# Up projection of the conv FFN: the staging tiles for PSUM copies are shared by the two token halves of a feature block

A Trainium2 kernel in Tile, reviewed for correctness before it was run.

## The reference

~~~python
import jax
import jax.numpy as jnp
from jax import lax
import numpy as np
D_MODEL = 1024
BATCH = 1
SEQ = 1024
DEPTH = 2
N_META = 16
NORM_EPS = 1e-6
SSM_D_INNER = 2 * D_MODEL
SSM_HEAD_DIM = 64
SSM_HEADS = SSM_D_INNER // SSM_HEAD_DIM
SSM_GROUPS = 4
SSM_HEADS_PER_GROUP = SSM_HEADS // SSM_GROUPS
SSM_STATE = 128
SSM_CONV = 4
SSM_CHUNK = 256
SSM_CONV_DIM = SSM_D_INNER + 2 * SSM_GROUPS * SSM_STATE
SSM_IN_DIM = SSM_D_INNER + SSM_CONV_DIM + SSM_HEADS
SB_HEAD_DIM = 64
SB_HEADS = D_MODEL // SB_HEAD_DIM
SB_WIDTH = SB_HEADS * SB_HEAD_DIM
SB_Q_BLOCK = 128
D_FF = 256 * ((8 * D_MODEL // 3 + 255) // 256)
FFN_CONV = 3
kernel_name = 'hybrid_ssd_stickbreaking_yoco'
def _rmsnorm(x, g):
    x32 = x.astype(jnp.float32)
    y = x32 * lax.rsqrt(jnp.mean(x32 * x32, axis=-1, keepdims=True) + NORM_EPS)
    return (y * g.astype(jnp.float32)).astype(x.dtype)
def _causal_dwconv(x, w, bias):
    width = w.shape[0]
    L = x.shape[1]
    xp = jnp.pad(x, ((0, 0), (width - 1, 0), (0, 0)))
    y = xp[:, 0:L] * w[0] + bias
    for k in range(1, width):
        y = y + xp[:, k:k + L] * w[k]
    return y
def _ssd_mixer(u, w_in, conv_w, conv_b, dt_bias, a_log, d_skip, gate_g, w_out):
    b, L, _ = u.shape
    G, E, P, N, Q = SSM_GROUPS, SSM_HEADS_PER_GROUP, SSM_HEAD_DIM, SSM_STATE, SSM_CHUNK
    f32 = jnp.float32
    z, xbc, dt_raw = jnp.split(u @ w_in, [SSM_D_INNER, SSM_D_INNER + SSM_CONV_DIM], axis=-1)
    xbc = jax.nn.silu(_causal_dwconv(xbc, conv_w, conv_b))
    xs, b_in, c_in = jnp.split(xbc, [SSM_D_INNER, SSM_D_INNER + G * N], axis=-1)
    dt = jax.nn.softplus(dt_raw.astype(f32) + dt_bias.astype(f32))
    a = -jnp.exp(a_log.astype(f32))
    pf = (-N_META) % Q
    pe = (-(pf + L)) % Q
    nc = (pf + L + pe) // Q
    def to_chunks(t, tail):
        return jnp.pad(t, ((0, 0), (pf, pe), (0, 0))).reshape((b, nc, Q) + tail)
    x_c = to_chunks(xs, (G, E, P)).astype(f32)
    b_c = to_chunks(b_in, (G, N)).astype(f32)
    c_c = to_chunks(c_in, (G, N)).astype(f32)
    dt_c = to_chunks(dt, (G, E))
    xdt = x_c * dt_c[..., None]
    a_cs = jnp.cumsum(jnp.transpose(dt_c * a.reshape(G, E), (0, 3, 4, 1, 2)), axis=-1)
    causal = jnp.tril(jnp.ones((Q, Q), dtype=bool))
    decay_in = jnp.exp(jnp.where(causal, a_cs[..., :, None] - a_cs[..., None, :], -jnp.inf))
    cb = jnp.einsum('bclgn,bcsgn->bgcls', c_c, b_c)
    y_diag = jnp.einsum('bgcls,bgecls,bcsgep->bclgep', cb, decay_in, xdt)
    decay_to_end = jnp.exp(a_cs[..., -1:] - a_cs)
    chunk_states = jnp.einsum('bclgn,bgecl,bclgep->cbgepn', b_c, decay_to_end, xdt)
    chunk_decay = jnp.moveaxis(jnp.exp(a_cs[..., -1]), -1, 0)
    def step(state, inp):
        s_new, d = inp
        return state * d[..., None, None] + s_new, state
    _, prev_states = lax.scan(step, jnp.zeros((b, G, E, P, N), f32), (chunk_states, chunk_decay))
    y_off = jnp.einsum('bclgn,cbgepn,bgecl->bclgep', c_c, prev_states, jnp.exp(a_cs))
    y = (y_diag + y_off).reshape(b, nc * Q, SSM_D_INNER)[:, pf:pf + L]
    y = y + (xs.reshape(b, L, SSM_HEADS, P).astype(f32) * d_skip.astype(f32)[:, None]).reshape(b, L, SSM_D_INNER)
    hg = (y * jax.nn.silu(z.astype(f32))).reshape(b, L, G, SSM_D_INNER // G)
    hg = hg * lax.rsqrt(jnp.mean(hg * hg, axis=-1, keepdims=True) + NORM_EPS)
    hg = hg.reshape(b, L, SSM_D_INNER) * gate_g.astype(f32)
    return hg.astype(u.dtype) @ w_out
def _stick_breaking_attention(q, k, v):
    b, L, H, Dh = q.shape
    lp = -(-L // SB_Q_BLOCK) * SB_Q_BLOCK
    pad = ((0, 0), (0, lp - L), (0, 0), (0, 0))
    q, k, v = jnp.pad(q, pad), jnp.pad(k, pad), jnp.pad(v, pad)
    scale = Dh ** -0.5
    outs = []
    for i in range(lp // SB_Q_BLOCK):
        t0, t1 = i * SB_Q_BLOCK, (i + 1) * SB_Q_BLOCK
        logits = jnp.einsum('bthd,bshd->bhts', q[:, t0:t1], k[:, :t1]).astype(jnp.float32) * scale
        t_idx = t0 + jnp.arange(SB_Q_BLOCK)[:, None]
        s_idx = jnp.arange(t1)[None, :]
        visible = s_idx < t_idx
        log_keep = jnp.where(visible, jax.nn.log_sigmoid(-logits), 0.0)
        later = lax.cumsum(log_keep, axis=3, reverse=True) - log_keep
        log_w = jnp.where(visible, jax.nn.log_sigmoid(logits) + later, -jnp.inf)
        w = jnp.exp(log_w).astype(v.dtype)
        outs.append(jnp.einsum('bhts,bshd->bthd', w, v[:, :t1]))
    return jnp.concatenate(outs, axis=1)[:, :L]
def _conv_ffn(u, w_up, conv_w, conv_b, w_down):
    h = _causal_dwconv(u @ w_up, conv_w, conv_b)
    g, val = jnp.split(h, 2, axis=-1)
    return (jax.nn.silu(g) * val) @ w_down
def setup_inputs(seed: int = 0) -> dict:
    key = jax.random.key(seed)
    ks = jax.random.split(key, 32)
    n_a = DEPTH // 2
    n_b = DEPTH - n_a
    f32 = jnp.float32
    def nrm(k, shape, scale):
        return jax.random.normal(k, shape, f32) * scale
    def gain(k, shape):
        return 1.0 + 0.02 * jax.random.normal(k, shape, f32)
    dt0 = jnp.exp(jax.random.uniform(ks[6], (n_a, SSM_HEADS), f32, np.log(1e-3), np.log(1e-1)))
    dt_bias = dt0 + jnp.log(-jnp.expm1(-dt0))
    return {
        'x': jax.random.normal(ks[0], (BATCH, SEQ, D_MODEL), f32),
        'meta_tokens': nrm(ks[1], (N_META, D_MODEL), 1.0),
        'ssd_norm': gain(ks[2], (n_a, D_MODEL)),
        'ssd_w_in': nrm(ks[3], (n_a, D_MODEL, SSM_IN_DIM), D_MODEL ** -0.5),
        'ssd_conv_w': nrm(ks[4], (n_a, SSM_CONV, SSM_CONV_DIM), SSM_CONV ** -0.5),
        'ssd_conv_b': nrm(ks[5], (n_a, SSM_CONV_DIM), 0.02),
        'ssd_dt_bias': dt_bias,
        'ssd_a_log': jnp.log(jax.random.uniform(ks[7], (n_a, SSM_HEADS), f32, 1.0, 16.0)),
        'ssd_d_skip': jax.random.uniform(ks[8], (n_a, SSM_HEADS), f32, 0.5, 1.5),
        'ssd_gate_norm': gain(ks[9], (n_a, SSM_D_INNER)),
        'ssd_w_out': nrm(ks[10], (n_a, SSM_D_INNER, D_MODEL), SSM_D_INNER ** -0.5),
        'kv_norm': gain(ks[11], (D_MODEL,)),
        'w_kv': nrm(ks[12], (D_MODEL, 2 * SB_WIDTH), D_MODEL ** -0.5),
        'sb_norm': gain(ks[13], (n_b, D_MODEL)),
        'sb_w_q': nrm(ks[14], (n_b, D_MODEL, SB_WIDTH), D_MODEL ** -0.5),
        'sb_w_o': nrm(ks[15], (n_b, SB_WIDTH, D_MODEL), SB_WIDTH ** -0.5),
        'ffn_norm': gain(ks[16], (DEPTH, D_MODEL)),
        'ffn_w_up': nrm(ks[17], (DEPTH, D_MODEL, 2 * D_FF), D_MODEL ** -0.5),
        'ffn_conv_w': nrm(ks[18], (DEPTH, FFN_CONV, 2 * D_FF), FFN_CONV ** -0.5),
        'ffn_conv_b': nrm(ks[19], (DEPTH, 2 * D_FF), 0.02),
        'ffn_w_down': nrm(ks[20], (DEPTH, D_FF, D_MODEL), D_FF ** -0.5),
        'final_norm': gain(ks[21], (D_MODEL,)),
    }
def reference(x, meta_tokens, ssd_norm, ssd_w_in, ssd_conv_w, ssd_conv_b, ssd_dt_bias, ssd_a_log,
              ssd_d_skip, ssd_gate_norm, ssd_w_out, kv_norm, w_kv, sb_norm, sb_w_q, sb_w_o,
              ffn_norm, ffn_w_up, ffn_conv_w, ffn_conv_b, ffn_w_down, final_norm):
    b = x.shape[0]
    n_a = DEPTH // 2
    h = jnp.concatenate([jnp.broadcast_to(meta_tokens[None], (b, N_META, D_MODEL)).astype(x.dtype), x], axis=1)
    L = h.shape[1]
    k_shared = None
    v_shared = None
    for layer in range(DEPTH):
        if layer < n_a:
            h = h + _ssd_mixer(_rmsnorm(h, ssd_norm[layer]), ssd_w_in[layer], ssd_conv_w[layer],
                               ssd_conv_b[layer], ssd_dt_bias[layer], ssd_a_log[layer],
                               ssd_d_skip[layer], ssd_gate_norm[layer], ssd_w_out[layer])
        else:
            if layer == n_a:
                kv = _rmsnorm(h, kv_norm) @ w_kv
                k_shared, v_shared = jnp.split(kv.reshape(b, L, 2, SB_HEADS, SB_HEAD_DIM), 2, axis=2)
                k_shared, v_shared = k_shared[:, :, 0], v_shared[:, :, 0]
            j = layer - n_a
            q = (_rmsnorm(h, sb_norm[j]) @ sb_w_q[j]).reshape(b, L, SB_HEADS, SB_HEAD_DIM)
            o = _stick_breaking_attention(q, k_shared, v_shared).reshape(b, L, SB_WIDTH)
            h = h + o @ sb_w_o[j]
        h = h + _conv_ffn(_rmsnorm(h, ffn_norm[layer]), ffn_w_up[layer], ffn_conv_w[layer],
                          ffn_conv_b[layer], ffn_w_down[layer])
    return _rmsnorm(h, final_norm)[:, N_META:]
_drawn_inputs = setup_inputs
def setup_inputs(seed=0):
    import zlib
    import numpy as np
    out = dict(_drawn_inputs(seed))
    spreads = {}
    factors = {'ssd_gate_norm': 3.409,
     'kv_norm': 6.223,
     'sb_norm': 8.0,
     'ffn_norm': 3.678,
     'ffn_conv_b': 3.706,
     'final_norm': 2.754}
    for name, (base, spread) in spreads.items():
        noise = np.random.default_rng([zlib.crc32(name.encode()), seed]).standard_normal(out[name].shape)
        drawn = base * np.exp(spread * noise) if base else spread * noise
        out[name] = jnp.asarray(drawn.astype(out[name].dtype))
    for name, factor in factors.items():
        out[name] = (out[name] * factor).astype(out[name].dtype)
    return out
~~~

## The kernel before

This version passed the check below.

Parts that the change does not touch are left out, as marked.

~~~python
from contextlib import ExitStack
from itertools import chain, cycle
import concourse.bass as bass
import concourse.tile as tile
from concourse import mybir
from concourse._compat import with_exitstack
F32 = mybir.dt.float32
F32R = mybir.dt.float32r
AF = mybir.ActivationFunctionType
ALU = mybir.AluOpType
P = 128
D = 1024
KD = D // P
META = 16
SEQ = 1024
L = META + SEQ
EPS = 1e-6
CB = 116
CH = [(c * CB, min(CB, L - c * CB)) for c in range(9)]
TT = [(0, 348), (348, 348), (696, 344)]
TW = 352
QW = 1056
HALO = 4
NQ = 28
NFT = 12
FNS = (260, 256)
HB = 2
FW = 264
ORG = META - HB
GROUPS = 4
GH = 8
HEADS = GROUPS * GH
DI = 2048
ST = 128
FF = 2816
KF = FF // P
PAIRS = 8
SMB, LGB = 3, 2
DT0 = 0
LAG = 2
EARLY = 2
PACE = (2, 2, 2, 2, 1, 2, 2, 2, 1), (2, 2, 2, 2, 2, 2, 8, 5, 5), (2, 2, 2, 2, 2, 2, 8, 5, 5), (2, 2, 2, 2, 2, 2, 3, 3, 3)
NW = 8
SUMS = ((6, 1), (3, 6), (7, 6), (3, 5), (5, 7)), ((4, 7), (2, 1))
ORD = ((0, 0), (1, 0), (0, 1), (1, 1), (0, 2), (1, 2))
XC = [(c * P, min(P, L - c * P)) for c in range(9)]
XG = [(0, 3 * P), (3 * P, 3 * P), (6 * P, L - 6 * P)]
XB, SQD = 9, (1, 4, 7)
SCALE = 0.125
_PAR = {}
# ... lines 51 to 58 left out
NPAR = _n
class Trunk:
    def __init__(self, ctx, tc, a):
        self.tc, self.nc, self.a = tc, tc.nc, a
        nc = self.nc
        self.cp = ctx.enter_context(tc.tile_pool(name="cp", bufs=1))
        self.qp = ctx.enter_context(tc.tile_pool(name="qp", bufs=NQ))
        self.tmps = ctx.enter_context(tc.tile_pool(name="up", bufs=8))
        self.wp = ctx.enter_context(tc.tile_pool(name="wp", bufs=3))
        self.sp = ctx.enter_context(tc.tile_pool(name="sp", bufs=SMB, space=bass.MemoryType.PSUM))
        self.dp = ctx.enter_context(tc.tile_pool(name="dp", bufs=1, space=bass.MemoryType.DRAM))
# ... lines 70 to 76 left out
    def Q(self, s, dt=F32):
        return self.qp.tile([P, QW], dt, tag="Q", name=self.nm(s))
    def tmp(self, s):
        return self.tmps.tile([P, TW], F32, tag="U", name=self.nm(s))
    def mm(self, s="mm"):
        return self.lp.tile([P, 512], F32, tag="mm", name=self.nm(s), bufs=2)
    def sm(self, s="sm"):
        return self.sp.tile([P, 512], F32, tag="sm", name=self.nm(s))
    def lg(self, s="lg"):
        return self.lp.tile([P, 512], F32, tag="lg", name=self.nm(s), bufs=LGB)
    def banks(self):
        return self.tc.tile_pool(name=self.nm("lp"), bufs=1, space=bass.MemoryType.PSUM)
    def ex(self, s="ex"):
        return self.sp.tile([P, 512], F32, tag="ex", name=self.nm(s), bufs=1)
    def small(self, s):
        return self.cp.tile([P, 4], F32, tag=s, name=self.nm(s), bufs=4)
# ... lines 93 to 95 left out
    def consts(self):
        nc, cp = self.nc, self.cp
        self.params = cp.tile([P, NPAR], F32, tag="params", name="params")
        nc.gpsimd.dma_start(self.params, self.a["params"])
        self.ident = cp.tile([P, P], F32, tag="ident", name="ident")
# ... lines 101 to 103 left out
        self.fold = cp.tile([P, HEADS], F32, tag="fold", name="fold")
# ... lines 105 to 107 left out
        self.one = cp.tile([P, 1], F32, tag="one", name="one")
        nc.vector.memset(self.one, 1.0)
        self.ones = cp.tile([P, P], F32, tag="ones", name="ones")
        nc.vector.memset(self.ones, 1.0)
        self.eps = cp.tile([P, 1], F32, tag="eps", name="eps")
        nc.vector.memset(self.eps, EPS)
        self.less_gain = cp.tile([P, 2 * KD], F32, tag="less_gain", name="less_gain")
        nc.vector.tensor_scalar(self.less_gain, self.par("ffn_norm0", 0, 2 * KD), -1.0, None, op0=ALU.mult)
        self.zero = cp.tile([P, HALO], F32, tag="zero", name="zero")
        nc.vector.memset(self.zero, 0.0)
        self.past = cp.tile([P, CB], F32, tag="past", name="past")
# ... lines 119 to 121 left out
    def load_w(self, src, n, gain=None, pool=None, tags=("wh", "wl")):
        nc = self.nc
        pool = pool or self.wp
        w32 = self.wp.tile([P, 1024], F32, tag="w32", name=self.nm("w32"))
        nc.sync.dma_start(w32[:, :n], src)
        if gain is not None:
            v = w32[:, :n].rearrange("p (k c) -> p k c", k=KD)
            g = gain.unsqueeze(2).to_broadcast([P, KD, n // KD])
            nc.gpsimd.tensor_tensor(v, v, g, op=ALU.mult)
        wh = pool.tile([P, 1024], F32R, tag=tags[0], name=self.nm("wh"))
        wl = pool.tile([P, 1024], F32R, tag=tags[1], name=self.nm("wl"))
# ... lines 133 to 199 left out
    def norm(self, h, j, u):
        s0, n = TT[j]
        if u is None:
            u = [(self.Q("uh", F32R), self.Q("ul", F32R)) for _ in range(KD)] + [self.rp.tile([P, QW], F32, tag="r", name=self.nm("r"))]
# ... lines 204 to 244 left out
    def load_x(self, pool, mx):
        nc, a = self.nc, self.a
        H = HEADS
        ss = self.cp.tile([P, 9], F32, tag="ss0", name="ss0")
        nc.vector.memset(ss, 1.0)
        wdt = self.wp.tile([P, 1024], F32, tag="w32", name="wdt")
        self.ln_exp()
        d = self.dp.tile([KD, P, L], F32, tag="h0_d", name="h0_d")
        r9 = mx.tile([P, 3, 3], F32, tag="r9", name="r9")
        rx = mx.tile([P, 9], F32, tag="rx", name="rx")
        dt = []
        xs = []
        for c, (t0, n) in enumerate(XC):
            xt = pool.tile([P, D], F32, tag="x", name=self.nm("x"), bufs=XB)
# ... lines 259 to 278 left out
        def stream(j):
            g0, gn = XG[j]
            s0, nn = TT[j]
            for c in range(3 * j, 3 * j + 3):
                n = XC[c][1]
                t = self.wp.tile([P, D], F32, tag="wl", name=self.nm("junk"))
# ... lines 285 to 317 left out
        rd = self.dp.tile([9, P], F32, tag="r_d", name="r_d")
# ... lines 319 to 339 left out
    def dt_path(self, parts, r9, cp):
        nc, a = self.nc, self.a
        H, C = HEADS, 9 * HEADS
        heads = cp.tile([P, 2, H], F32, tag="heads", name="heads")
# ... lines 344 to 347 left out
        G = 3 * H
# ... lines 349 to 353 left out
        self.cols = cp.tile([P, 3, 9, H], F32, tag="cols", name="cols")
        R = slice(0, CB), slice(0, C)
# ... lines 356 to 384 left out
        self.cd = cp.tile([P, 9, H], F32, tag="cd", name="cd")
# ... lines 386 to 389 left out
        self.acs_d = self.dp.tile([9, H, CB], F32, tag="acs_d", name="acs_d")
        self.ea_d = self.dp.tile([9, H, CB], F32, tag="ea_d", name="ea_d")
# ... lines 392 to 411 left out
    def in_group(self, u, g, out, pool):
        def block(col, cv, i):
            row = []
            src, tile = self.in_block(u, col, cv, row)
            def first(w, j):
                if j == 0:
                    out[i] = pool.tile([P, L], F32, tag="row", name=self.nm("row"), bufs=1) if i == 4 and g % 2 == 0 else self.Q("xbc")
                    row.append(out[i])
                tile(w, j)
            return src, first
        return [block(2 * DI + g * P, 16 + g, 4), block(2 * DI + (GROUPS + g) * P, 20 + g, 5)] + [
            block(DI + (4 * g + q) * P, 4 * g + q, q) for q in range(4)]
    def gate_group(self, u, g, x, acc, later):
        nc = self.nc
        tt = nc.vector.tensor_tensor
        def block(q):
            def tile(w, j):
                s0, n = TT[j]
# ... lines 430 to 448 left out
            return self.a["w_in"][4 * g + q], tile
        return [block(q) for q in range(4)]
    def gate_norm(self, g, x, acc, j):
        s0, n = TT[j]
# ... lines 453 to 505 left out
    def ssd_decays(self, g, ct, c, pool):
# ... lines 507 to 510 left out
        dk = pool.tile([P, GH * CB], F32, tag="D", name=self.nm("D"))
# ... lines 512 to 515 left out
        if c:
            ce = pool.tile([P, GH * CB], F32, tag="E", name=self.nm("E"), bufs=2)
# ... lines 518 to 528 left out
    def ssd_front(self, g, x, bt, ct, c, dk, pool):
# ... lines 530 to 541 left out
        cbm = pool.tile([P, CB], F32, tag="cbm", name=self.nm("cbm"), bufs=2)
        tt(cbm[:n, :n], pcb[:n, :n], self.past[:n, :n], op=ALU.mult)
        xdt = pool.tile([P, GH, 64], F32, tag="xdt", name=self.nm("xdt"), bufs=2)
# ... lines 545 to 547 left out
        if c < 8:
            pb = self.sm("pb")
            nc.tensor.transpose(pb[:n, :P], bt[:, t0:e], self.ident)
            bk = pool.tile([P, P], F32, tag="bk", name=self.nm("bk"), bufs=2)
            nc.scalar.activation(bk[:n], pb[:n, :P], AF.Copy)
            xde = pool.tile([P, GH, 64], F32, tag="xde", name=self.nm("xde"), bufs=2)
            tt(xde[:n], xdt[:n], self.cols[:n, 2, cc, h0 : h0 + GH].unsqueeze(2).to_broadcast([n, GH, 64]), op=ALU.mult)
        return xdt, xde, bk
    def ssd_back(self, g, x, c, dk, ce, xdt, xde, bk, state, pool):
# ... lines 557 to 562 left out
        if c < 8:
            ps = self.lg("S")
            nc.tensor.matmul(ps, bk[:n], xde[:n].rearrange("p h d -> p (h d)"), start=True, stop=True)
            new = pool.tile([P, GH, 64], F32, tag="state", name=self.nm("state"), bufs=2)
# ... lines 567 to 583 left out
    def mixer(self, mx):
        with self.tc.tile_pool(name="start", bufs=3) as pool:
            hd, u, *dt = self.load_x(pool, mx)
            dt = self.dt_path(*dt, mx)
        with self.tc.tile_pool(name="ssd", bufs=3) as pool:
# ... lines 589 to 597 left out
            def gate(g):
# ... lines 599 to 602 left out
                def spill(q):
                    if q == 0:
                        yd[g] = self.dp.tile([4, P, L], F32, tag=f"y{g}_d", name=f"y{g}_d")
# ... lines 606 to 634 left out
            E = mybir.EngineType
# ... lines 636 to 693 left out
    def last_weights(self, src, pool):
        out = []
        for i in range(KD // 2):
            w32 = self.wp.tile([P, 1024], F32, tag="w32", name=self.nm("w32"))
            self.nc.sync.dma_start(w32.rearrange("p (r c) -> p r c", r=4), src[:, :, 2 * P * i : 2 * P * (i + 1)].rearrange("r p c -> p r c"))
            if i == 2:
                wh, wl = (self.wp.tile([P, 1024], F32R, tag=t, name=self.nm(t)) for t in ("wh", "wl"))
# ... lines 701 to 707 left out
    def enter_ffn(self, layer, h, last, w0, pool):
        nc, F = self.nc, FNS[layer]
        r = self.rp.tile([P, QW], F32, tag="r", name=self.nm("r"))
        edges = [0] + [HB + F * j for j in range(1, 5)]
        if layer == 0:
            edges[0] = HB
            nc.gpsimd.tensor_copy(r[:, :HB], self.zero[:, :HB])
        tiles = [(x, y - x) for x, y in zip(edges, edges[1:])]
        d = self.dp.tile([KD, P, 4 * F], F32, tag=f"hm{layer}", name=f"hm{layer}")
        banks = cycle((self.mm, self.lg, self.ex, self.mm, self.lg))
        ms = {}
        def quarter(j, work=iter(()), pulls=()):
            ws, ops, off = last[j // 2]
            i0 = 4 - len(ops)
            o, n = tiles[j]
            ms[j] = self.sm("ms")
            group = (KD, 2, 1, 1)[j]
            for f in range(KD):
                self.accumulate(h, f, o, n, lambda i, f: tuple(w[:, i0 + i] for w in ws[f]), ops, off, next(banks))
                q = self.tmp("sq")[:, :n]
                nc.scalar.activation(q, h[f][:, o : o + n], AF.Square)
                if f % group:
                    nc.vector.tensor_tensor(total, total, q, op=ALU.add)
                else:
                    total = q
                if f % group == group - 1:
                    nc.tensor.matmul(ms[j][:, :n], self.ones, total, start=f < group, stop=f == KD - 1, skip_group_check=True)
                for _ in range(pulls[f] if pulls else 0):
                    next(work, None)
            factors(j)
            store(j)
        def factors(j):
            o, n = tiles[j]
            c = r[:, o : o + n]
            b, ps = self.tmp("y")[:, :n], ms.pop(j)[:, :n]
            if j == 0:
                self.ln_exp()
            nc.scalar.activation(c, ps, AF.Ln, scale=1.0 / D, bias=self.eps)
            nc.scalar.activation(c, c, AF.Exp, scale=-0.5)
            nc.scalar.activation(b, c, AF.Square, scale=(0.5 / D) ** 0.5)
            stt = nc.vector.scalar_tensor_tensor
            stt(b, ps, EPS * D, b, op0=ALU.add, op1=ALU.mult)
            stt(c, b, 1.5, c, op0=ALU.subtract, op1=ALU.mult)
        def rest():
            forms.append(form_tiles())
            yield from self.forms(h, r, 1, layer, forms[1][1:], pool)
        def form_tiles():
            wide = [(self.Q("bh", F32R), self.Q("bl", F32R)) for _ in range(KD // 4)]
            for x in wide[1]:
                nc.gpsimd.memset(x.bitcast(F32)[:, HB + 2 * F : 2 * FW], 0.0)
            own = {i: (self.Q("bh", F32R), self.Q("bl", F32R)) for i in (0, 2, 3, 4, 6)}
            out = {i: [tuple(x[:, k * FW : k * FW + HB + F] for x in own[i]) for k in range(KD // 2)] for i in own}
            both = [tuple(x[:, k % 2 * 2 * FW : k % 2 * 2 * FW + HB + 2 * F] for x in wide[k // 2]) for k in range(KD // 2)]
            out[1] = [tuple(x[:, : HB + F] for x in hl) for hl in both]
            out[5] = [tuple(x[:, F :] for x in hl) for hl in both]
            two = lambda x, q: x[:, 2 * q * FW : 2 * (q + 1) * FW].rearrange("p (k c) -> p k c", k=2)[:, :, : HB + F]
            pairs = {i: [tuple(two(x, q) for x in own[i]) for q in range(KD // 4)] for i in (2, 3, 4, 6)}
            return out, out, both, pairs
        def store(j):
            for k in range(KD):
                nc.sync.dma_start(d[k, :, F * j : F * (j + 1)], h[k][:, HB + F * j : HB + F * (j + 1)])
        forms = [form_tiles()]
        w0 = self.up_weights(layer, 0, pool, w0)
        quarter(0)
        work = chain(self.forms(h, r, 0, layer, forms[0][1:], pool), self.scaled_tile(h, r, 2, layer))
        for j, pulls in ((1, (0, 0, 1, 1, 1, 1, 1, 1)), (2, (1, 1, 2, 2, 1, 2, 1, 2)), (3, (2,) * KD)):
            quarter(j, work, pulls)
        for _ in work:
            pass
        return d, w0, forms, rest()
    def scaled_tile(self, h, r, j, layer):
        F = FNS[layer]
        c = slice(F * j + HB * (j > 0), F * (j + 1) + HB)
        for k in range(KD):
            self.nc.vector.scalar_tensor_tensor(h[k][:, c], h[k][:, c], self.less_gain[:, KD * layer + k : KD * layer + k + 1], r[:, c], op0=ALU.mult, op1=ALU.mult)
            yield
    def ft(self, pool, s="ft"):
        return pool.tile([P, 2 * FW], F32, tag="ft", name=self.nm(s), bufs=NFT // 2)
    def forms(self, h, r, t, layer, tiles, pool):
        nc, F = self.nc, FNS[layer]
        N, N2 = HB + F, HB + 2 * F
        tt = nc.vector.tensor_tensor
        out, both, pairs = tiles
        s = slice(2 * F * t, 2 * F * t + N2)
        half = range(KD // 2)
        def parts(hl, x):
            nc.scalar.activation(hl[0], x, AF.Copy)
            tt(hl[1], x, hl[0].bitcast(F32), op=ALU.subtract)
        wide = {}
        def less(i, k, x, y):
            if k % 2 == 0:
                wide[i, k // 2] = self.ft(pool).rearrange("p (k c) -> p k c", k=2)[:, :, :N]
            z = wide[i, k // 2][:, k % 2]
            tt(z, x, y, op=ALU.subtract)
            return z
        def both_parts(i, q):
            parts(pairs[i][q], wide[i, q])
        b1, b2 = ([h[k + x][:, s] for k in half] for x in (0, KD // 2))
        b11, b12, b21, b22 = ([x[:, c] for x in b] for b in (b1, b2) for c in (slice(0, N), slice(F, N2)))
        t1, t2, t3, t4 = ({} for _ in range(4))
        if t == 0:
            scaled = self.scaled_tile(h, r, 0, layer)
            for k in half:
                next(scaled)
                parts(out[0][k], b11[k])
                yield
            for k in half:
                next(scaled)
                parts([x[:, :N] for x in both[k]], b21[k])
                yield
        else:
            for k in half:
                parts(out[0][k], b11[k])
                yield
        scaled = self.scaled_tile(h, r, 2 * t + 1, layer)
        for k in half:
            next(scaled)
            t1[k] = less(3, k, b12[k], b11[k])
            yield
        for k in half:
            next(scaled)
            t2[k] = less(2, k, b22[k], t1[k])
            if k % 2:
                both_parts(2, k // 2)
            yield
        for k in half:
            if k % 2 == 0:
                both_parts(3, k // 2)
            t3[k] = less(4, k, b22[k], b12[k])
            yield
        for k in half:
            c = slice(0 if t else N, N2)
            parts([x[:, c] for x in both[k]], b2[k][:, c])
            t4[k] = less(6, k, b21[k], t2[k])
            if k % 2:
                yield
        for i in (4, 6):
            for q in range(KD // 4):
                both_parts(i, q)
                yield
    def up_parts(self, t, n, own, b, pool):
        p, tags = (pool, ("fh", "fl")) if own else (self.wp, ("wh", "wl"))
        hi, lo = (p.tile([P, 1024], F32R, tag=tag, name=self.nm(tag)) for tag in tags)
        self.nc.scalar.activation(hi[:, :n], t, AF.Copy)
        (self.nc.vector if b < 2 else self.nc.gpsimd).tensor_tensor(lo[:, :n], t, hi[:, :n].bitcast(F32), op=ALU.subtract)
        return hi, lo
    def up_raw(self, layer, b):
        out = [self.wp.tile([P, 1024], F32, tag="w32", name=self.nm("w32")) for _ in range(2)]
        for t, i in zip(out, (b, KF + b)):
            self.nc.sync.dma_start(t, self.a["w_up"][layer, i])
        return out
    def up_sums(self, b, g, v, pool):
        H = D // 2
        tt = (self.nc.vector if b < 2 else self.nc.gpsimd).tensor_tensor
        x, y = (pool.tile([P, QW], F32, tag="x32", name=self.nm("x32"), bufs=2) for _ in range(2))
        tt(x[:, :H], v[:, :H], v[:, H:], op=ALU.add)
        tt(x[:, H:D], x[:, :H], g[:, :H], op=ALU.subtract)
        f2 = self.up_parts(x[:, :D], D, True, b, pool)
        tt(y[:, :H], g[:, :H], v[:, :H], op=ALU.subtract)
        tt(y[:, H:D], g[:, H:], x[:, H:D], op=ALU.subtract)
        return f2, self.up_parts(y[:, :D], D, True, b, pool)
    def up_weights(self, layer, b, pool, sums=None):
        H = D // 2
        g, v = self.up_raw(layer, b)
        f1 = self.up_parts(g, D, False, b, pool)
        f2, f3 = sums or self.up_sums(b, g, v, pool)
        f4 = self.up_parts(v[:, H:], H, False, b, pool)
        return [(*f1, 0), (*f1, H), (*f2, H), (*f2, 0), (*f3, 0), (*f3, H), (*f4, 0)]
    def up(self, layer, w0, forms, rest, pool):
        nc, F = self.nc, FNS[layer]
        tt = nc.vector.tensor_tensor
        N = HB + F
        cw, cb = f"ffn_conv_w{layer}", f"ffn_conv_b{layer}"
        d = self.dp.tile([KF, P, 4 * F], F32, tag=f"g{layer}", name=f"g{layer}")
        def block(b, t, w):
            def product(i, ps, start=True):
                wh, wl, c0 = w[i]
                for k in range(KD // 2):
                    c = slice(c0 + k * P, c0 + k * P + P)
                    self.mm3(ps[:, :N], wh[:, c], wl[:, c], *forms[t][0][i][k], start and k == 0, k == KD // 2 - 1, not start)
                return ps
            def conv(x, i, back=False):
                o = self.tmp("c")[:, :F]
                back = x[:, :F] if back else None
                self.conv(x, o, F, 3, HB, lambda q: self.par(cw, (KF * i + b) * 3 + q), self.par(cb, KF * i + b), last=back if i else None)
                if i == 0:
                    nc.scalar.activation(o if back is None else back, o, AF.Silu)
                return o if back is None else back
            def done(o, x, y, j):
                self.last_up = tt(o, x, y, op=ALU.mult)
                nc.sync.dma_start(d[b, :, F * j : F * j + F], o)
            def copy(ps):
                s = self.ft(pool)
                nc.scalar.activation(s[:, :N], ps[:, :N], AF.Copy)
                return s
            add = lambda o, x, y: tt(o[:, :N], x[:, :N], y[:, :N], op=ALU.add)
            x = product(0, self.mm("p"))
            p1 = copy(x)
            yield
            y = product(2, self.sm("p"))
            add(y, y, p1)
            u2 = copy(y)
            yield
            z = product(3, (self.ex if next(turn) else self.lg)("p"))
            p5 = copy(z)
            add(z, z, u2)
            yield
            g0 = conv(product(1, x, False), 0)
            yield
            add(p5, product(4, y, False), p5)
            v1 = conv(p5, 1)
            yield
            done(v1, conv(product(5, z, False), 0, True), v1, 2 * t + 1)
            yield
            done(g0, conv(product(6, y, False), 1, True), g0, 2 * t)
            yield
        turn = cycle((0, 0, 1))
        for b in range(KF):
            w = self.up_weights(layer, b, pool) if b else w0
            s, t = (block(b, t, w) for t in range(2))
            if b:
                for _ in zip(s, t):
                    pass
            else:
                next(rest)
                for _ in s:
                    for _ in range(3):
                        next(rest, None)
                for _ in t:
                    pass
        return d
    def down(self, layer, gd, hd, pool, after):
        nc, a, F = self.nc, self.a, FNS[layer]
        H, S = D // 2, 2 * F
        parts = [(0, S)] if S <= 512 else [(0, F), (F, F)]
        tt = nc.vector.tensor_tensor
        ADD, SUB = ALU.add, ALU.subtract
        half = lambda j: slice(S - S * j, 2 * S - S * j)
        def behind_up(ins):
            nosync = mybir.DependencyInfo(mybir.DependencyClass.NoSync, mybir.DependencyReason.DATA)
            self.tc.add_manual_dep(ins.ins, self.last_up.ins.name, nosync, reason="behind the up projection")
        def pair(t, w):
            return t[:, : 2 * w].rearrange("p (q c) -> p q c", q=2)
        class Set:
            def __init__(me, s):
                me.k, me.b, me.w = 2 * s, {}, {}
                me.tags = iter([(pool, "fh"), (pool, "fl"), (pool, "fh"), (pool, "fl")] if s % 2 else [(self.wp, "w32"), (pool, "x32"), (self.wp, "w32"), (self.wp, "w32")])
            def load_g(me, i, j):
                me.b[i, j] = pair(self.Q("b"), QW // 2)[:, :, :S]
                nc.sync.dma_start(me.b[i, j], gd[NW * i + me.k : NW * i + me.k + 2, :, half(j)].rearrange("q p c -> p q c"))
            def load_w(me, j, i):
                p, tag = next(me.tags)
                t = p.tile([P, QW if tag == "x32" else 1024], F32, tag=tag, name=self.nm("w"))[:, :D]
                nc.sync.dma_start(t.rearrange("p (q c) -> p q c", q=2), a["w_down"][layer, NW * i + me.k : NW * i + me.k + 2, :, H * j : H * j + H].rearrange("q p c -> p q c"))
                me.w[j, i] = t
            def operands(me, i):
                b, w = me.b, me.w
                b11, b12, b21, b22 = b[0, 0], b[0, 1], b[1, 0], b[1, 1]
                a11, a12, a21, a22 = w[0, 0], w[0, 1], w[1, 0], w[1, 1]
                if i == 7:
                    behind_up(tt(a21, a11, a21, op=SUB))
                    behind_up(tt(b12, b22, b12, op=SUB))
                elif i == 6:
                    tt(a21, a22, a21, op=SUB)
                    tt(b11, b11, b12, op=ADD)
                elif i == 5:
                    tt(a11, a11, a21, op=ADD)
                    tt(b12, b22, b11, op=SUB)
                elif i == 3:
                    tt(a21, a12, a21, op=SUB)
                elif i == 4:
                    tt(b11, b21, b11, op=SUB)
                x, y = {1: (b11, a11), 7: (b12, a21), 6: (b11, a21), 5: (b12, a11), 3: (b22, a21), 4: (b11, a22), 2: (b21, a12)}[i]
                gh, gl = (pair(self.Q(z, F32R), QW // 2)[:, :, :S] for z in ("gh", "gl"))
                wh, wl = (self.wp.tile([P, 1024], F32R, tag=z, name=self.nm(z)) for z in ("wh", "wl"))
                nc.scalar.activation(wh, y, AF.Copy)
                tt(wl, y, wh.bitcast(F32), op=SUB)
                nc.scalar.activation(gh, x, AF.Copy)
                tt(gl, x, gh.bitcast(F32), op=SUB)
                return gh, gl, wh, wl
        kinds = cycle((self.mm, self.sm, self.lg, self.sm, self.mm, self.sm, self.lg, self.ex))
        def part(ps, op, f, t, first):
            gh, gl, wh, wl = op
            o, n = parts[t]
            for q in range(2):
                c, e = slice(q * H + f * P, q * H + f * P + P), slice(o, o + n)
                self.mm3(ps[:, :n], wh[:, c], wl[:, c], gh[:, q, e], gl[:, q, e], first and q == 0, not first and q == 1)
        def sums():
            for todo in SUMS:
                for f in range(4):
                    for x, y in todo:
                        tt(acc[x, f], acc[x, f], acc[y, f], op=ADD)
                        yield
        FIRST = ("g", 0, 0), ("w", 0, 0), ("g", 1, 1), ("g", 0, 1), ("w", 1, 0), ("w", 1, 1), ("w", 0, 1), ("g", 1, 0)
        NEXT = {5: FIRST[:2], 3: FIRST[2:3] + FIRST[4:5], 4: FIRST[3:4] + FIRST[5:6], 2: FIRST[6:]}
        rounds = [[Set(s) for s in (r, r + 1)] for r in range(0, NW // 2, 2)]
        def load(sets, what):
            for kind, i, j in what:
                for x in sets:
                    (x.load_g if kind == "g" else x.load_w)(i, j)
        load(rounds[0], FIRST)
        h = [self.Q("h") for _ in range(KD)]
        a16 = [self.Q("p") for _ in range(4)]
        a7 = [self.Q("p") for _ in range(2)]
        acc = {}
        for f in range(4):
            acc[1, f], acc[6, f] = a16[f][:, :S], a16[f][:, S : 2 * S]
            acc[7, f] = a7[f // 2][:, f % 2 * S : f % 2 * S + S]
            acc[2, f], acc[3, f] = h[f][:, half(0)], h[f][:, half(1)]
            acc[4, f], acc[5, f] = h[4 + f][:, half(0)], h[4 + f][:, half(1)]
        def add(i, f, t, ps, first):
            o, n = parts[t]
            x = acc[i, f][:, o : o + n]
            if first and i in (1, 5, 6, 7):
                nc.scalar.activation(x, ps[:, :n], AF.Copy)
            else:
                tt(x, x, ps[:, :n], op=ADD)
        rows = range(2 * NW, KF)
        ws, us = [], {}
        def weights(b, hi, lo):
            w32 = self.wp.tile([P, 1024], F32, tag="w32", name=self.nm("w32"))
            nc.sync.dma_start(w32, a["w_down"][layer, b])
            nc.scalar.activation(hi, w32, AF.Copy)
            tt(lo, w32, hi.bitcast(F32), op=SUB)
            ws.append((hi, lo))
        def tokens(x):
            us[x] = []
            for b in rows:
                t = self.Q("g", F32R)
                hi, lo = t[:, :S], t[:, QW // 2 : QW // 2 + S]
                nc.sync.dma_start(lo.bitcast(F32), gd[b, :, S * x : S * x + S])
                nc.scalar.activation(hi, lo.bitcast(F32), AF.Copy)
                tt(lo, lo.bitcast(F32), hi.bitcast(F32), op=SUB)
                us[x].append((hi, lo))
        own = lambda: (pool.tile([P, 1024], F32R, tag=z, name=self.nm(z)) for z in ("fh", "fl"))
        common = lambda: (self.wp.tile([P, 1024], F32R, tag=z, name=self.nm(z)) for z in ("wh", "wl"))
        plan = [(r, i, x) for r in range(len(rounds)) for i in (1, 7, 6, 5, 3, 4, 2) for x in range(2)]
        made = {}
        def make(n):
            if n < len(plan):
                r, i, x = plan[n]
                made[n] = rounds[r][x].operands(i)
                if r + 1 < len(rounds) and i in NEXT:
                    load([rounds[r + 1][x]], NEXT[i])
        make(0)
        for m in range(0, len(plan), 2):
            r, i, _ = plan[m]
            last = r + 1 == len(rounds)
            ps = {}
            if r == 0 and i == 7:
                for f in range(KD):
                    nc.sync.dma_start(h[f][:, : 2 * S] if f < 4 else h[f][:, half(0)], hd[f] if f < 4 else hd[f, :, half(0)])
            if last and i == 2:
                h22 = [self.Q("h22") for _ in range(2)]
                h22 = [h22[f // 2][:, f % 2 * S : f % 2 * S + S] for f in range(4)]
                for f in range(4):
                    nc.sync.dma_start(h22[f], hd[4 + f, :, half(1)])
            for x in range(2):
                make(m + x + 1)
                if last and i == 4 and x:
                    weights(rows[0], *own())
                if last and i == 2 and not x:
                    tokens(0)
                    weights(rows[1], *own())
                    weights(rows[2], *(self.Q(z, F32R)[:, :D] for z in ("wh", "wl")))
                    for b in rows[3:]:
                        weights(b, *common())
                for t, f in ((t, f) for t in range(len(parts)) for f in range(4)):
                    if x == 0:
                        ps[t, f] = next(kinds)("acc")
                    part(ps[t, f], made[m + x], f, t, x == 0)
                    if x == 1:
                        add(i, f, t, ps.pop((t, f)), r == 0)
                del made[m + x]
        banks = cycle((self.mm, self.mm, self.ex, self.lg, self.lg))
        res, work = None, sums()
        for j in range(4):
            out = h if j > 1 else h[:4] + h22
            for f in range(KD):
                self.accumulate(out, f, F * j, F, lambda i, f: (ws[i][0][:, f * P : f * P + P], ws[i][1][:, f * P : f * P + P]), us[j // 2], S * (j // 2), next(banks))
                for _ in range(2 if j == 0 else 1):
                    next(work, None)
            if j == 0:
                tokens(1)
            else:
                if j == 1:
                    for f in range(4):
                        tt(acc[5, f], acc[5, f], h22[f], op=ADD)
                res = after(h, j - 1, res)
        return res
    def heads(self, u, p, pool):
        nc, a = self.nc, self.a
        class Pair:
            def __init__(me):
                me.w, me.qd, me.ps = {}, {}, {}
                me.late, me.old = [], []
            def load(me, kind):
                src, gain = {"k": (a["w_kv"][p], "kv_norm"), "q": (a["w_q"][p], "sb_norm"), "v": (a["w_kv"][PAIRS + p], "kv_norm")}[kind]
                w32 = self.wp.tile([P, 1024], F32, tag="w32", name=self.nm("w32"))
# ... lines 1107 to 1109 left out
                elif kind == "v":
                    me.v = pool.tile([P, 9, P], F32, tag="v", name=self.nm("v"), bufs=2)
                    me.ends = pool.tile([P, 9], F32, tag="ends", name=self.nm("ends"), bufs=2)
# ... lines 1113 to 1117 left out
                def part_halves():
                    me.w[kind] = [self.wp.tile([P, 1024], F32R, tag=t, name=self.nm(t)) for t in ("wh", "wl")]
# ... lines 1120 to 1125 left out
            def half(me, kind, j, h):
                s0, n = TT[j]
                if h == 0:
                    me.ps[kind, j] = self.pj.tile([P, 512], F32, tag="mm", name=self.nm("pj"), bufs=2)
# ... lines 1130 to 1162 left out
            def stack(me, j, q):
                n = TT[j][1]
                out = []
                for a, own in enumerate((slice(0, 64), slice(64, P))):
                    t = self.Q("qs", F32R) if j else pool.tile([P, 2 * TW], F32R, tag="qs", name=self.nm("qs"), bufs=2)
# ... lines 1168 to 1187 left out
    def token_factors(self, r, pool):
        nc = self.nc
        self.rt = pool.tile([P, 9], F32, tag="rt", name=self.nm("rt"), bufs=1)
# ... lines 1191 to 1198 left out
    def weigh(self, i, jj, qd, ks, prev, pool, ps):
# ... lines 1200 to 1204 left out
        kp = pool.tile([P, 2, TW], F32, tag="kp", name=self.nm("kp"), bufs=6)
# ... lines 1206 to 1249 left out
    def attention(self, u, pool):
        od = self.dp.tile([PAIRS, P, L], F32, tag="o_d", name="o_d")
# ... lines 1252 to 1258 left out
        both = lambda p: p.tile([P, 2, 512], F32, tag="lg2", name=self.nm("lg"))
# ... lines 1260 to 1314 left out
    def o_proj(self, hd, od, pool):
# ... lines 1316 to 1318 left out
        F = FNS[1]
# ... lines 1320 to 1342 left out
    def finish_tile(self, h, j):
        nc, out = self.nc, self.a["out"]
        if j == 0:
            self.gfin = self.wp.tile([P, D], F32, tag="w32", name="gfin")
# ... lines 1347 to 1352 left out
        def flip(t0, b):
# ... lines 1354 to 1356 left out
            return p
        if not last:
            accs = self.square_sum([h[k][:, s0 : s0 + n] for k in range(KD)], n, D)
            pss = self.sm("fs")
# ... lines 1361 to 1366 left out
        else:
            s2 = self.cp.tile([P, 2, 2], F32, tag="fs2", name="fs2")
            flipped = {(i, b): flip(t0, b) for i, t0 in chunks for b in range(2)}
            for i, _ in chunks:
                for b in range(2):
                    p, q = flipped[i, b], self.wp.tile([P, D], F32, tag="wl", name=self.nm("junk"))[:, :512]
                    if b:
                        c = self.wp.tile([P, D], F32, tag="wh", name=self.nm("copy"))[:, :512]
# ... lines 1375 to 1381 left out
        for i, t0 in chunks:
            y = self.Q("y")[:, :D]
            for b in range(2):
# ... lines 1385 to 1389 left out
                if last:
                    nc.sync.dma_start(out[t0 : t0 + P, w], y[:, w])
            if not last:
                nc.sync.dma_start(out[t0 : t0 + P, :], y)
    def run(self, ctx):
        tc = self.tc
        with self.banks() as self.lp:
            with tc.tile_pool(name="mx", bufs=1) as mx:
                hd, y3, yd, y2, end = self.mixer(mx)
            self.rp = ctx.enter_context(tc.tile_pool(name="rp", bufs=1))
            with tc.tile_pool(name="ff0", bufs=2) as pool:
                d, *forms = self.out_proj(hd, y3, yd, y2, end, pool)
                g = self.up(0, *forms, pool)
                h1 = self.dp.tile([KD, P, L], F32, tag="h1_d", name="h1_d")
# ... lines 1404 to 1408 left out
        with tc.tile_pool(name="att", bufs=2) as pool, self.banks() as self.lp:
            E = mybir.EngineType
            with tc.manual_schedule(engines={E.PE, E.DVE, E.Activation, E.Pool}):
                od = self.attention(u, pool)
        with tc.tile_pool(name="ff1", bufs=2) as pool, self.banks() as self.lp:
# ... lines 1414 to 1454 left out
def kernel(**inputs):
# ... lines 1456 to 1460 left out
    a = {k: nc.dram_tensor(f"in_{k}", v.shape, mybir.dt.from_np(v.dtype), kind="ExternalInput").ap() for k, v in arrays.items()}
    a["out"] = nc.dram_tensor("out_0", (SEQ, D), F32, kind="ExternalOutput").ap()
# ... lines 1463 to 1467 left out
~~~

## The change

Each block of the up projection copies three partial products out of PSUM into `ft` tiles. These are `2 * FW` columns wide, while one copy fills only `N = HB + F` of them. The change lets the two token halves of a block share one tile per copy, with half `t` using columns `t * FW` to `t * FW + FW`. A block then needs three `ft` tiles instead of six, so the six slots can cover two blocks and the next block's copies need not wait for the current block's.

~~~diff
--- before.py
+++ after.py
@@ -878,9 +878,9 @@
         tt = nc.vector.tensor_tensor
         N = HB + F
         cw, cb = f"ffn_conv_w{layer}", f"ffn_conv_b{layer}"
         d = self.dp.tile([KF, P, 4 * F], F32, tag=f"g{layer}", name=f"g{layer}")
-        def block(b, t, w):
+        def block(b, t, w, copies):
             def product(i, ps, start=True):
                 wh, wl, c0 = w[i]
                 for k in range(KD // 2):
                     c = slice(c0 + k * P, c0 + k * P + P)
@@ -895,22 +895,24 @@
                 return o if back is None else back
             def done(o, x, y, j):
                 self.last_up = tt(o, x, y, op=ALU.mult)
                 nc.sync.dma_start(d[b, :, F * j : F * j + F], o)
-            def copy(ps):
-                s = self.ft(pool)
+            def copy(i, ps):
+                if i not in copies:
+                    copies[i] = self.ft(pool)
+                s = copies[i][:, t * FW : t * FW + FW]
                 nc.scalar.activation(s[:, :N], ps[:, :N], AF.Copy)
                 return s
             add = lambda o, x, y: tt(o[:, :N], x[:, :N], y[:, :N], op=ALU.add)
             x = product(0, self.mm("p"))
-            p1 = copy(x)
+            p1 = copy(1, x)
             yield
             y = product(2, self.sm("p"))
             add(y, y, p1)
-            u2 = copy(y)
+            u2 = copy(2, y)
             yield
             z = product(3, (self.ex if next(turn) else self.lg)("p"))
-            p5 = copy(z)
+            p5 = copy(5, z)
             add(z, z, u2)
             yield
             g0 = conv(product(1, x, False), 0)
             yield
@@ -923,9 +925,10 @@
             yield
         turn = cycle((0, 0, 1))
         for b in range(KF):
             w = self.up_weights(layer, b, pool) if b else w0
-            s, t = (block(b, t, w) for t in range(2))
+            copies = {}
+            s, t = (block(b, t, w, copies) for t in range(2))
             if b:
                 for _ in zip(s, t):
                     pass
             else:
~~~

## The check

The check is the build for the chip, then a run in the instruction-level simulator with its race detector on. The run must end, and the outputs must be finite and agree with the reference within bounds. The ways it can end:

A. it passes
B. a data race: two accesses to the same memory (SBUF, PSUM or DRAM) that nothing orders, a PSUM bank conflict among them
C. a semaphore race: a wait that different increments can meet, or an increment or clear that is not ordered with a wait and can change what the wait sees
D. deadlock or hang: instructions wait on each other for ever, whether the build finds the cycle, the simulator stops, or the run times out
E. NaN or inf turns up in an output or on the way
F. wrong values: finite, but they differ from the reference by more than the check allows
G. a read of memory that was never written or still holds another tile's data, or an access out of bounds
H. the build refuses the kernel: no space, an operand or instruction that the hardware rules do not allow, or a check of the builder such as low-precision accumulation
I. the chip stops the program with an error

## The review, before the run

**Indices and shapes.** `copies[i][:, t * FW : t * FW + FW]` gives columns 0–263 and 264–527 of a 528-column tile. `N` is 262 in layer 0 and 258 in layer 1, so the halves are disjoint and in bounds. `conv(p5, 1)` and `add` take slices as before. Every column read was written by the copy of the same half.

**Closures.** `copies = {}` is new for each `b` and is passed as an argument. Keys 1, 2 and 5 are distinct, and no tile leaks between blocks.

**Ordering.** Tile tracks the ScalarE write, the VectorE add and the later reads. Sharing a tile can add waits but cannot remove any that the data needs. PSUM use (`mm`, `sm`, `lg`, `ex`) and the matmul flags are unchanged, and so are the values.

**Blocks b ≥ 1.** `zip(s, t)` runs the halves in step, so the three tiles live about as long as before. Six slots cover two blocks, which is safe.

**Block 0: the slots of tag `ft` (least trusted).** Here `s` runs to its end while `rest` builds the operands of `t`, and only then does `for _ in t` run. A tile is released after all its accessors. The three tiles of block 0, C1, C2 and C5, therefore now live until `t` has used them. Before, `s` alone released its own three.

`rest` is `forms(..., 1, ...)`, and its `less` also draws on `ft`, with `bufs=NFT // 2` = 6. It takes eight tiles in the order W3a, W3b, W2a, W2b, W4a, W4b, W6a, W6b. With `s` yielding seven times and three steps of `rest` after each, the first writes come in this order: C1, C2, W3a, W3b, C5, W2a, W2b, W4a. The first six fill the slots, and W2b needs a seventh.

What could be released to make room:
- C1 needs `add(y, y, p1)` in `t`. That needs `product(2)` on the second token half, whose operand `pairs[2][1]` is made from W2b. C2 and C5 come later still in `t`.
- W2a is last read by `less(6, ...)`, which writes W6a, a later tile of the same tag.
- W3a and W3b are released only after `both_parts(3, q)`. That call comes later in the code but could be moved forward, if `own[3]` can get its two Q slots.

**Q slots at that point.** `h` has 8 tiles at least 1042 columns wide. They must be Q tiles: the visible pools (28 Q tiles, `up`, `wp`, `rp`, `fh`/`fl`, `x32`, `ft`) already take about 203 KiB per partition. The Trainium skill's SBUF page gives about 208 KiB usable.

The first operand set holds 14 Q tiles (5 `own` pairs and 2 `wide` pairs) through all 22 blocks. That leaves 28 − 8 − 14 = 6. In the second set, `wide[1]` (its memsets), `own[0]` and `own[2]` take exactly those six.

So `own[3]` must wait for two `h` tiles. The first to go are `h[0]` and `h[1]`, last read in `t3[k] = less(4, k, b22[k], b12[k])`, which writes W4a. W4a also needs an `ft` slot and comes after W2b.

The circle closes: W2b waits for W3a's slot, W3a for `own[3]`, `own[3]` for `h[0]` and `h[1]`, those for W4a, and W4a for W2b and a slot. The other three slots wait for `t`, which waits for W2b. Reordering ready work does not help.

**Same count on the old code.** `s` depends only on the first operand set, so its copies are released. `rest` then needs five tiles at once (W3a, W3b, W2a, W2b, W4a) before `own[3]` gets its slots, and five fit in six. After the change only three slots are left for those five. Layer 1 has the same structure.

A slot deadlock of this kind is found at build time, before any value is computed. The remaining doubt is the hidden allocation of `h`. If Q had spare slots, the reordering of `both_parts(3, 0)` could save the schedule.

A 7%, B 1%, C 0%, D 88%, E 0%, F 1%, G 1%, H 2%, I 0%

Forecast: D

## The result

The version deadlocked.

~~~text
DeadlockException: Deadlock detected!
Tile fh_1212_9047 (needed by I-9049, InstActivation from kernel.py::851) is waiting for a slot of tag 'fh' of pool 'ff0' (bufs=2); all of that tag's slots are held by fh_1009_7657, fh_1011_7663.
Tile wh_1216_9057 (needed by I-9059, InstActivation from kernel.py::851) is waiting for a slot of tag 'wh' of pool 'wp' (bufs=3); all of that tag's slots are held by wh_1083_8020, wh_1085_8024, wh_1208_9039.
Tile w32_1264_9553 (needed by I-9555, InstDMACopy from kernel.py::857) is waiting for a slot of tag 'w32' of pool 'wp' (bufs=3); all of that tag's slots are held by w32_1207_9036, w32_1235_9294, w32_1236_9295.
Tile x32_1239_9302 (needed by I-9304, InstTensorTensor from kernel.py::863) is waiting for a slot of tag 'x32' of pool 'ff0' (bufs=2); all of that tag's slots are held by x32_1210_9043, x32_1211_9044.
Tile bh_1175_8732 (needed by I-8834, InstActivation from kernel.py::794) is waiting for a slot of tag 'Q' of pool 'qp' (bufs=28); all of that tag's slots are held by bh_1067_8000, bh_1069_8002, bh_1071_8006, bh_1073_8008, bh_1075_8010, bh_1077_8012, bh_1079_8014, bh_1169_8724, bh_1171_8728, bh_1173_8730, bl_1068_8001, bl_1070_8003, bl_1072_8007, bl_1074_8009, bl_1076_8011, bl_1078_8013, bl_1080_8015, bl_1170_8725, bl_1172_8729, bl_1174_8731, h_859_6638, h_866_6689, h_873_6740, h_886_6834, h_893_6885, h_900_6936, h_907_6987, h_914_7038.
Tile ft_1191_8828 (needed by I-8829, InstTensorTensor from kernel.py::801) is waiting for a slot of tag 'ft' of pool 'ff0' (bufs=6); all of that tag's slots are held by ft_1182_8753, ft_1184_8775, ft_1185_8778, ft_1186_8783, ft_1188_8798, ft_1189_8804.
Tile p_1220_9076 (needed by I-9077, InstMatmult from kernel.py::138) is waiting for a slot of tag 'mm' of pool 'lp_1' (bufs=2); all of that tag's slots are held by p_1199_8920, p_1218_9061.
If the tiles on a line above must be live at the same time, raise bufs= for their tag or give some of them another tag.
  line 1466, in kernel: with tile.TileContext(nc, schedule_with_timeline_sim=True) as tc:
~~~

## The repair

A later version passed the same check. Against the failing version:

~~~diff
--- before.py
+++ after.py
@@ -921,19 +921,19 @@
             yield
             done(v1, conv(product(5, z, False), 0, True), v1, 2 * t + 1)
             yield
             done(g0, conv(product(6, y, False), 1, True), g0, 2 * t)
             yield
         turn = cycle((0, 0, 1))
         for b in range(KF):
             w = self.up_weights(layer, b, pool) if b else w0
             copies = {}
-            s, t = (block(b, t, w, copies) for t in range(2))
+            s, t = (block(b, t, w, copies if b else {}) for t in range(2))
             if b:
                 for _ in zip(s, t):
                     pass
             else:
                 next(rest)
                 for _ in s:
                     for _ in range(3):
                         next(rest, None)
                 for _ in t:
~~~

## Why

**Fault.** In `up`, the failing version creates `copies = {}` once per block and hands it to both halves: `block(b, t, w, copies)`. Tiles C1, C2 and C5 (keys 1, 2, 5) are then released only after the second half's last access. For `b >= 1` the halves run in step under `zip(s, t)`. In block 0, `s` and `rest` are traced to their end before `for _ in t`, so the three tiles stay live while `rest` builds the operands that `t` needs.

**Code order in block 0.** The numbers in the tile names can be counted along the code. `nm` is left out, so this is an inference, but every tile in the message that was counted fits.
- First `copy` of `s`: C1 = `ft_1182`. Second: C2 = `ft_1184`.
- `less(3, ...)` in `rest`: W3a = `ft_1185`, W3b = `ft_1186`.
- Third `copy`: C5 = `ft_1188`.
- `less(2, 0, ...)`: W2a = `ft_1189`. All six slots are now taken, and these are the six holders that the message lists.
- `less(2, 2, ...)`: W2b = `ft_1191`, the tile that waits (I-8829).
- Five instruction numbers later, `both_parts(3, 0)` first writes `own[3]` = `bh_1175` (I-8834), which waits for a Q slot.
- Then `less(4, 0, ...)` writes W4a, later `less(6, ...)` writes W6a, and last comes `t`, whose first product is `p_1199`.

**Why no holder lets go.** Each last access lies after W2b in code order.
- C1 needs `add(y, y, p1)` in `t`. That needs `product(2, ...)` on `pairs[2][1]`, which is made from W2b. C2 and C5 come later still in `t`.
- W2a is last read by `less(6, ...)`, which writes W6a, a later tile of the same tag.
- W3a and W3b need `both_parts(3, q)`, so they need `own[3]`. All 28 Q slots are held: 14 by the first operand set, 6 by `wide[1]`, `own[0]` and `own[2]` of the second, 8 by `h`. The first to be released would be `h[0]`, after W4a is written. W4a is an `ft` tile first written after W2b.

So W2b waits for W3a, W3a for `own[3]`, `own[3]` for `h[0]`, `h[0]` for W4a, and W4a for W2b. Reordering other ready work cannot break this.

The `fh`, `x32`, `wh`, `w32` and `mm` lines are followers. By the same count, `fh_1212` and `p_1220` belong to block 1. The weights of block 0 cannot be released while `t` is stuck.

**Before the change.** `s` reads only the first operand set, so its own copies were released as it advanced. W3a, W3b, W2a, W2b and W4a fit in six slots, and that version passed.

**Repair.** The one changed line passes `copies if b else {}`. In block 0 each half gets a fresh dictionary, so the copies of `s` are again released without `t`, and `t` takes new tiles after `rest`. That removes the cycle rather than hiding it. The sharing stays for `b >= 1`, and the repaired version passed. The slicing `t * FW : t * FW + FW` and the key argument of `copy` are unchanged; the fault lies in the one dictionary that both halves of block 0 share.

**Not settled.** The build stopped in pool `ff0`, so layer 1 of the failing version was not run; its code is the same. Whether more `ft` slots would help, or fit, was not run. No timing of the sharing is shown.

## On a chip

No program came out of the build, so nothing reaches a chip. The cycle is one of slots: with these slot counts, and with the tiles of one tag first written in code order, the code asks for more `ft` tiles at once than there are slots, so reordering the other instructions would not serve it. The data alone do not forbid another order: `rest` reads nothing that `s` makes, so it could be traced before `s`, which was not run. This rests on the code and the tool message; nothing shown ran on a chip.

## The review in hindsight

The review was right in letter and mechanism. The deciding step was to follow the lifetime of the shared tiles through the one block that does not run its halves in step: "The three tiles of block 0, C1, C2 and C5, therefore now live until `t` has used them." It then listed the first writes of tag `ft` in code order and found that "W2b needs a seventh".

It also checked whether the W3 tiles could be freed early, which is the way out that reordering might have offered. It closed that by counting Q: 8 for `h`, 14 for the first set, 6 left. The message lists exactly those 28 holders, with `bh_1175` waiting.

That `h` lies in Q was inferred from the space left, since its allocation is not printed; the names `h_859_6638` to `h_914_7038` confirm it.

One small looseness: a sentence near the close, "The other three slots wait for `t`", names only the copies and leaves out W3b, which waits for `own[3]` as W3a does, and W2a, which waits for W6a. Both are covered in the list above it, so the argument stands.

## What to carry to other kernels

When two consumers come to share one tile, the tile lives until the later consumer's last access, so look for the trip where the consumers do not run in step. There, write out the first writes of the tag in code order up to the slot count. For each holder, name its last access and ask whether that access needs a tile still waiting, in this tag or in another full one. Using fewer tiles in total can still raise the number that must be live at once.
